# A change to a kernel

A Trainium2 kernel in raw Bass. Each change is traced through the code before it is run; then its result is given, and at the end why.

## The inputs

From the reference program:

~~~python
D_MODEL = 2048
BATCH = 1
SEQ = 512
DEPTH = 1
DEC_BATCH = 8
DEC_SEQ = 1
PAST_LEN = 4096
PAGE_SIZE = 128
N_GROUPS = 4
G_WIDTH = D_MODEL // N_GROUPS
A_CONV = 3
RET_HEADS = 4
RET_DK = G_WIDTH // RET_HEADS
RET_DV = G_WIDTH // RET_HEADS
RET_CHUNK = 128
ROPE_BASE = 10000.0
RWKV_HEAD = 64
RWKV_HEADS = G_WIDTH // RWKV_HEAD
W_LORA = 64
A_LORA = 64
G_LORA = 128
SHIFT_W = 3 * G_WIDTH + W_LORA + A_LORA + G_LORA
RWKV_GN_EPS = 64e-5
D_CONV = 31
N_MEM = 256
XA_HEADS = 4
XA_HD = D_MODEL // XA_HEADS
D_FF = 4 * D_MODEL
A_COLS = 3 * G_WIDTH
B_COLS = 4 * G_WIDTH
C_COLS = SHIFT_W
D_COLS = 2 * G_WIDTH
P_IN = A_COLS + B_COLS + C_COLS + D_COLS
EPS = 1e-6
kernel_name = 'hybrid_parallel_groups_decoder_step'
~~~

The reference program's inputs, by name, type and shape:

~~~text
x_prompt: float32 [1, 512, 2048]
x_sample: float32 [8, 1, 2048]
mem_prompt: float32 [1, 256, 2048]
state_conv_a: float32 [1, 8, 2, 512]
state_ret: float32 [1, 8, 4, 128, 128]
state_shift: float32 [1, 8, 1792]
state_wkv: float32 [1, 8, 8, 64, 64]
state_conv_d: float32 [1, 8, 30, 512]
cache_mem_k: float32 [1, 8, 256, 4, 512]
cache_mem_v: float32 [1, 8, 256, 4, 512]
g_mix: float32 [1, 2048]
w_in: float32 [1, 2048, 6400]
conv_a_w: float32 [1, 3, 512]
mu_c: float32 [1, 1792]
w0: float32 [1, 512]
w2: float32 [1, 64, 512]
a0: float32 [1, 512]
a2: float32 [1, 64, 512]
g2: float32 [1, 128, 512]
k_k: float32 [1, 512]
k_a: float32 [1, 512]
r_k: float32 [1, 512]
lnx_g: float32 [1, 512]
lnx_b: float32 [1, 512]
conv_d_w: float32 [1, 31, 512]
conv_d_b: float32 [1, 512]
ln_d_g: float32 [1, 512]
ln_d_b: float32 [1, 512]
w_out: float32 [1, 2048, 2048]
g_xa: float32 [1, 2048]
g_mem: float32 [1, 2048]
wq_x: float32 [1, 2048, 2048]
wk_x: float32 [1, 2048, 2048]
wv_x: float32 [1, 2048, 2048]
wo_x: float32 [1, 2048, 2048]
g_mlp: float32 [1, 2048]
w_up: float32 [1, 2048, 8192]
w_down: float32 [1, 8192, 2048]
g_final: float32 [2048]
~~~

## The kernel

This version passes the check below. Parts that the changes do not touch are left out, as marked.

~~~python
from contextlib import ExitStack
import numpy as np
import concourse.bass as bass
from concourse import mybir
F32 = mybir.dt.float32
F32R = mybir.dt.float32r
ACT = mybir.ActivationFunctionType
ALU = mybir.AluOpType
AX = mybir.AxisListType.X
P = 128
DM = 2048
KT = DM // P
# ... lines 13 to 15 left out
H2 = T // 2
# ... lines 17 to 31 left out
FB = 8
# ... lines 33 to 40 left out
UPG = FB * QT
DQ = KT // 4
GROUPS = UPG + FB * DQ
# ... lines 44 to 104 left out
CST = {}
# ... lines 106 to 113 left out
OFF_ACC = OFF_RSTD + T
OFF_SQ = OFF_ACC + T
OFF_STG = OFF_SQ + 2 * T
OFF_MISC = OFF_STG + 2 * T
OFF_Y = W_COLS - KT * T
# ... lines 119 to 123 left out
    def done(self, ins):
        self.n += 1
        ins.then_inc(self.sem, 1)
        self.eng.wait_ge(self.sem, self.base + self.n)
# ... lines 128 to 130 left out
def program(nc, A, O):
    ctx = ExitStack()
    with ctx:
        sems = {}
        def S(name):
            if name not in sems:
                sems[name] = ctx.enter_context(nc.semaphore(name))
            return sems[name]
        def at(kind, name):
            parts = ("x", "o", "m", "f") if kind in ("sq", "acc") else ("mem", "x", "y", "o", "a", "m")
            return parts.index(name) * (KT + (kind == "acc"))
# ... lines 142 to 149 left out
        ones, epst = (sb(n, [P, CST[n][1]]) for n in ("ones", "eps"))
# ... lines 151 to 173 left out
        sb("after", [P, 2 * FT * T - 2 * KT * NM])
        gp = ctx.enter_context(nc.psum_tensor("gp", [P, 2, 2, 512], F32))
        mp = ctx.enter_context(nc.psum_tensor("mp", [P, 4, 512], F32))
# ... lines 177 to 190 left out
        def pr(name, j):
            c = PRM[name][0] + j
            return prm[:, c:c + 1]
# ... lines 194 to 196 left out
        acc = wk(OFF_ACC, T)
        rstd = wk(OFF_RSTD, T)
        sq = wk(OFF_SQ, 2, T)
# ... lines 200 to 501 left out
        def b_dve(dve, h, step):
# ... lines 503 to 531 left out
            if step == 7:
# ... lines 533 to 536 left out
                for c in range(1, nrc):
                    mine(f"s{c - 1}")
                    V.scalar_tensor_tensor(out=b_s[:, c, :], in0=b_s[:, c - 1, :], scalar=gam[h] ** RC, in1=mp[:, 2, c * RC:(c + 1) * RC],
                                           op0=ALU.mult, op1=ALU.add).then_inc(updates, 1)
# ... lines 541 to 551 left out
            if step == 9:
                dve.wait_ge(products, ret(RET_PE, h, "mean"))
                mine("os")
                V.scalar_tensor_tensor(out=halves(b_o), in0=mp[:, 0:2, 0:H2], scalar=-1.0 / RC, in1=halves(b_o), op0=ALU.mult, op1=ALU.add).then_inc(updates, 1)
            if step == 10:
                dve.wait_ge(copies, ret(RET_ACT, h, "std"))
                V.reciprocal(b_t, b_t).then_inc(updates, 1)
# ... lines 559 to 579 left out
        def act_in(act, lane, u):
# ... lines 581 to 594 left out
            if u == 39:
                for j in range(GT):
                    act.wait_ge(S("norm_xc"), j + 1)
                    nc.scalar.activation(d_t[:, j, :], d_c[:, j, :], ACT.Square).then_inc(S("norm_sq"), 1)
# ... lines 599 to 743 left out
        def c_act(act, lane):
# ... lines 745 to 754 left out
            for n in range(2):
                act.wait_ge(S("c_turned"), n + 1)
                nc.scalar.activation(cs_T[:, 16 * n:16 * n + 16, :], w_banks[1][:, 2 * n:2 * n + 2, :].rearrange("p q (b j) -> p (q b) j", b=8),
                                     ACT.Copy).then_inc(S("c_t"), 1)
            def ahead(i):
# ... lines 760 to 763 left out
                nc.scalar.activation(g_iv, c_ld[:, :, ts], ACT.Exp, scale=-1.0).then_inc(S("wkv_gates"), 1)
            def main(i, z, step):
# ... lines 766 to 771 left out
                if step == 1:
                    act.wait_ge(products, nth(BY_PE, i, "bk"))
                    nc.scalar.activation(w_nat[z][:, 0:2, :, :], quarter(z, 0), ACT.Copy).then_inc(copies, 1)
                for l in range(1, LEVELS):
                    if step == 2 * l + 1:
                        act.wait_ge(products, nth(BY_PE, i, f"W{l}"))
                        nc.scalar.activation(w_W[z], quarter(z, 0, 0), ACT.Copy).then_inc(copies, 1)
                        if i == NCH - 1 and l < LEVELS - 1:
# ... lines 780 to 782 left out
                            for k in Y_ORDER[3 * l - 3:3 * l]:
                                nc.scalar.activation(xh[:, k, :], Y[:, k, :], ACT.Copy).then_inc(S("xh"), 1)
                if step == 12:
                    act.wait_ge(products, nth(BY_PE, i, "rhs"))
                    nc.scalar.activation(w_Y[z], quarter(z, 1, 0), ACT.Copy).then_inc(copies, 1)
                if step == 13:
                    act.wait_ge(products, nth(BY_PE, i, "sol"))
                    nc.scalar.activation(w_UD[z][:, 0, :, :], quarter(z, 0, 0), ACT.Copy, scale=-1.0).then_inc(copies, 1)
# ... lines 791 to 797 left out
            def square(j):
                act.wait_ge(S("norm_xc"), base("c", "xc") + j + 1)
                nc.scalar.activation(c_t[:, j, :], c_o[:, j, :], ACT.Square).then_inc(S("norm_sq"), 1)
            def root(j):
# ... lines 802 to 812 left out
        def c_pe(pe, early):
# ... lines 814 to 932 left out
            def var(j):
                pe.wait_ge(S("norm_sq"), base("c", "sq") + j + 1)
# ... lines 935 to 972 left out
        def c_dve(dve, lane):
# ... lines 974 to 1032 left out
            def main(i, z, step):
# ... lines 1034 to 1038 left out
                def both(m):
# ... lines 1040 to 1042 left out
                if step == 1:
                    dve.wait_ge(products, nth(BY_PE, i, "AB"))
                    V.tensor_tensor(AB, quarter(z, 2), both(m_lt[:, :]), ALU.mult).then_inc(updates, 1)
# ... lines 1046 to 1051 left out
                    V.tensor_tensor(RR, quarter(z, 3), both(m_le[:, :]), ALU.mult).then_inc(updates, 1)
# ... lines 1053 to 1069 left out
                if step == 13:
# ... lines 1071 to 1073 left out
                    V.tensor_tensor(x_dS, c_S, w_end[:, i % 4, :].unsqueeze(2).broadcast_to([P, GT, CH]), ALU.mult).then_inc(updates, 1)
                if step == 14:
# ... lines 1076 to 1079 left out
                    V.tensor_tensor(c_S, quarter(z, 2, 1), x_dS, ALU.add).then_inc(updates, 1)
            def with_bonus(i, z, step):
# ... lines 1082 to 1096 left out
                if step == 9 and i < GT:
                    dve.wait_ge(S("c_bonus"), 3 * i + 2)
                    V.tensor_scalar(Y[:, 8 + i, :], Y[:, 8 + i, :], pr("lnx_b", i), None, ALU.add).then_inc(S("c_bonus"), 1)
# ... lines 1100 to 1103 left out
            def center(j):
                dve.wait_ge(S("norm_mean"), base("c", "mean") + j + 1)
                V.scalar_tensor_tensor(out=halves(c_o[:, j, :]), in0=mp[:, 0:2, 0:H2], scalar=-1.0 / 64,
                                       in1=halves(c_o[:, j, :]), op0=ALU.mult, op1=ALU.add).then_inc(S("norm_xc"), 1)
            def scale(j):
# ... lines 1109 to 1111 left out
                V.scalar_tensor_tensor(out=c_o[:, j, :], in0=c_o[:, j, :], scalar=pr("lnx_g", j), in1=Y[:, 8 + j, :],
                                       op0=ALU.mult, op1=ALU.add).then_inc(S("c_sum"), 1)
# ... lines 1114 to 1127 left out
        def act_mix(act, lane):
            c_act(act, lane)
            for k in Y_ORDER[-GT:]:
                act.wait_ge(S("c_done"), k - 7)
                nc.scalar.activation(xh[:, k, :], Y[:, k, :], ACT.Copy).then_inc(S("xh"), 1)
# ... lines 1133 to 1136 left out
        HT = KT // 4
# ... lines 1138 to 1172 left out
        def act_exp(act, h):
            act.wait_ge(S("t_bias"), h + 1)
            for t in range(NT):
                nc.scalar.activation(p_r[:, t, :], mp[:, t // 2, (t % 2) * NM:(t % 2 + 1) * NM], ACT.Exp, scale=XA_SCALE,
                                     bias=p_m[:, 1, t:t + 1], accum_out=p_m[:, 2, t:t + 1]).then_inc(S("t_exp"), 1)
        def act_sample_exp(act, h):
            act.wait_ge(S("s_bias"), h + 1)
            nc.scalar.activation(s_r, mp[:, 3, 0:NM], ACT.Exp, scale=XA_SCALE, bias=s_m[:, 1:2],
# ... lines 1181 to 1269 left out
        def dve_back(dve, lane, h):
            dve.wait_ge(S("s_back"), h + 1)
            rows = mp[:, 2, :].rearrange("p (d j r) -> p d j r", d=HT, j=4)
            lane.done(nc.vector.tensor_copy(Y[:, h * HT:(h + 1) * HT, NP:NP + 4], rows[:, :, :, 0]))
            lane.tell(nc.vector.tensor_copy(Y[:, h * HT:(h + 1) * HT, NP + 4:NP + 8], rows[:, :, :, 1]), S("s_out"), h + 1)
        def dve_norm(dve, lane, h):
# ... lines 1276 to 1280 left out
            lane.done(V.reciprocal(p_m[:, 2, :], p_m[:, 2, :]))
            lane.tell(V.tensor_tensor(p_r, p_r, p_m[:, 2, :].unsqueeze(2).broadcast_to([P, NT, NM]), ALU.mult), S("t_norm"), h + 1)
# ... lines 1283 to 1289 left out
        def dve_sample_norm(dve, lane, h):
# ... lines 1291 to 1295 left out
            lane.done(V.reciprocal(s_m[:, 2:3], s_m[:, 2:3]))
# ... lines 1297 to 1334 left out
        D = wk(OFF_Y, KT * T).rearrange("p (d q m t n) -> p d q m t n", d=DQ, q=2, m=2, t=2)
        acc_f, rstd_f = wk(0, 2, H2), wk(T, 2, H2)
        sq_f = wk(2 * T, 2, 2, 2 * H2)
        sq_l = wk(6 * T, 2, 2, 2, H2)
        s_f = wk(10 * T, 2, T)
        u_landed = [S(f"u_landed{b}") for b in range(2)]
        u_first = [S(f"u_first{c}") for c in range(4)]
        landed_sem = raw_landed + [S("raw4_landed")]
# ... lines 1343 to 1348 stand in the diff
            if g < UPG:
                return len(EV_UP) * g + EV_UP.index(what) + 1
            return len(EV_UP) * UPG + len(EV_DOWN) * (g - UPG) + EV_DOWN.index(what) + 1
        def D_tile(k):
            return D[:, k // 4, k % 4 // 2, k % 2, :, :].rearrange("p t n -> p (t n)")
        def raw_of(r):
            return raw4[:, :] if r % DEEP == RING else raw[:, r % DEEP, :]
        def sums_of(n):
# ... lines 1357 to 1388 left out
        def _(sp):
# ... lines 1390 to 1418 left out
            for w in range(4 * KT):
# ... lines 1420 to 1423 left out
                if w == 8:
                    sp.wait_ge(S("xl"), KT + at("xl", "o"))
                    sp.wait_ge(S("ss"), 3)
# ... lines 1427 to 1443 left out
            for g in range(GROUPS):
                for a in (A11, A21, A22, A12):
# ... lines 1446 to 1462 left out
                    else:
                        f, dq = (g - UPG) // DQ, (g - UPG) % DQ
                        n = f * KT + 4 * dq + (a in (A21, A22))
# ... lines 1466 to 1470 left out
        def _(pool):
            pool.wait_ge(lo_ready, RING)
            for i in range(1, U_MLP // RING):
                if i == U_OUT // RING + 1:
                    pool.wait_ge(S("wkv_updates0"), nth(BY_DVE, NCH - 2, "S"))
                    pool.wait_ge(S("wkv_updates1"), nth(BY_DVE, NCH - 1, "S"))
                    for m, k in enumerate(Y_ORDER[:-GT]):
                        pool.wait_ge(S("xh"), at("xh", "y") + m + 1)
# ... lines 1479 to 1491 left out
            for dq in range(DQ):
                pool.wait_ge(S("u_stored0"), 32 * (UPG // 2))
                if dq:
                    pool.wait_ge(S("u_stored1"), 32 * (UPG // 2))
                nc.gpsimd.memset(D[:, dq, :, :, :, :], 0.0).then_inc(S("m_zero"), 1)
            for g in range(UPG, GROUPS - DQ):
                f, dq = (g - UPG) // DQ + 1, (g - UPG) % DQ
                pool.wait_ge(unit_done, U_MLP + SEVEN * g)
                for i in range(2 * dq, min(2 * dq + 2, SEVEN)):
                    u_load(f, i)
                if UPG < g <= UPG + DQ:
                    dq = g - UPG - 1
                    pool.wait_ge(m_evac, ev(UPG + dq, "d_fin"))
                    pool.wait_ge(S(f"x_spilled{dq}"), 32)
                    if dq:
# ... lines 1507 to 1512 stand in the diff
                pe.wait_ge(evac, t + 1)
                last_unit = len(units) - 1
                for q, (s, k0) in enumerate(units):
                    pe.wait_ge(lo_ready, u + (q + 1))
                    for kt in range(UK):
                        if ready is not None:
                            pe.wait_ge(ready, base + k0 + kt + 1)
# ... lines 1520 to 1538 left out
            def gemm_tile(name, n, t0, u0, moving=x_moving, cols=two, then=None, each=None):
                product(n + t0, n % 2, ((2 * (n % 2), 0), (2 * (n % 2) + 1, UK)), 2 * n + u0, moving, cols,
                        S("xl") if n == 0 else None, at("xl", name), then, each)
            def sum_squares(name, n, cols):
                pe.wait_ge(S("acc"), n + at("acc", name))
                for h, (c0, c1) in enumerate(cols):
                    last = nc.tensor.matmul(mp[:, h, 0:c1 - c0], ones[:, :], acc[:, c0:c1], start=True, stop=True)
# ... lines 1546 to 1567 left out
            def gram(k):
                for b in range(2):
                    rows = Mm[:, k, b * P:(b + 1) * P]
                    last = nc.tensor.matmul(mp[:, b, 0:P], rows, rows, start=(k == 0), stop=(k == KT - 1))
                if k == KT - 1:
                    last.then_inc(S("gram"), 1)
            def sum_diagonal(q):
                if q == 0:
                    pe.wait_ge(S("norm_consts"), 48)
                    pe.wait_ge(S("diagonal"), 1)
                    nc.tensor.matmul(mp[:, 0, 0:NM], ones[:, :], acc[:, 0:NM], start=True, stop=True).then_inc(S("ss"), 1)
            for n in range(2 * KT):
                gemm_tile("mem", n, 0, U_KV, m_moving, mem, then=sum_diagonal if n == 1 else None, each=gram if n == 0 else None)
                if n == KT + 4:
                    sum_squares("x", KT + 1, two).then_inc(S("ss"), 1)
# ... lines 1583 to 1590 left out
            def out_tile(n, i):
                k = Y_ORDER[i]
                q, kt = k // UK, k % UK
                pe.wait_ge(S("xl"), at("xl", "y") + i + 1)
# ... lines 1595 to 1612 left out
            for n in range(KT):
                gemm_tile("o", n, t0 + KT, U_Q, then=(lambda q, n=n: pe_attn(pe, 2 * (n - HT) + q)) if n >= HT else None)
                if n == 0:
                    sum_squares("o", KT + 1, two).then_inc(S("ss"), 1)
# ... lines 1617 to 1621 left out
            part(0, 0, 0, UK, at("xl", "a"))
            pe_probs(pe, 3)
            part(0, 1, 0, UK // 2, at("xl", "a"))
# ... lines 1625 to 1631 left out
            part(0, 1, UK // 2, UK, at("xl", "a")).then_inc(unit_done, 2)
# ... lines 1633 to 1643 left out
            def seven_up(g):
                z = g % 2
                for i, bank in enumerate((pa(z), pc_(z), pb(z), pd(z), pc_(z), pa(z), pd(z))):
                    pe.wait_ge(S("m_lo"), SEVEN * g + i + 1)
                    if g == 0:
                        pe.wait_ge(S("xl"), at("xl", "m") + i + 1)
# ... lines 1650 to 1653 left out
                    if i == 1 and g == 1:
                        pe.wait_ge(S("root"), 5)
                    if i == 1 and g >= 2:
                        pe.wait_ge(m_evac, ev(g - 2, "cross"))
                    if i == 2 and g >= 2:
                        pe.wait_ge(m_evac, ev(g - 2, "u2"))
                    if i == 4:
                        pe.wait_ge(m_evac, ev(g, "w"))
                    if i == 5:
                        pe.wait_ge(S("m_t"), g + 1)
                    if i == 6:
                        pe.wait_ge(m_evac, ev(g, "c22"))
                    chain(g, i, bank, 0, UK, xs_hi[i], xs_lo[i], i < 4).then_inc(unit_done, 1)
                    if g == 0 and i == 3:
                        pe.wait_ge(S("acc"), KT + 1 + at("acc", "m"))
                        for h, (c0, c1) in enumerate(two):
                            last = nc.tensor.matmul(mp[:, 2 + h, 0:H2], ones[:, :], acc[:, c0:c1], start=True, stop=True)
                        last.then_inc(S("ss"), 1)
            def seven_down(g):
                d = g - UPG
                f, dq = d // DQ, d % DQ
                for i, bank in enumerate((two_a, two_c, two_b, two_d, two_c, two_a, two_d)):
# ... lines 1676 to 1678 left out
                    elif dq == 0 and i == 0:
                        pe.wait_ge(u_landed[f % 2], 16 * SEVEN * ((f + 1) // 2))
                    if i == 0:
                        pe.wait_ge(S("m_a"), UPG)
                        if d:
                            pe.wait_ge(m_evac, ev(g - 1, "a_fin"))
                    if i == 1:
                        pe.wait_ge(m_evac, ev(g - 1, "c_fin" if d else "cross"))
                    if i == 2:
                        pe.wait_ge(m_evac, ev(g - 1, "u2"))
                    if i == 3 and d:
                        pe.wait_ge(m_evac, ev(g - 1, "d_fin"))
                    if i == 4:
                        pe.wait_ge(m_evac, ev(g, "w"))
                    if i == 5:
                        pe.wait_ge(S("m_t"), g + 1)
# ... lines 1695 to 1711 stand in the diff
            def split(i, ubase, s):
                act.wait_ge(raw_landed[s], i * 16 + 16 * (ubase // RING + 1))
                if not (isinstance(i, int) and ubase + RING * i < RING):
                    act.wait_ge(unit_done, i * RING + (ubase + s - (RING - 1)))
                nc.scalar.activation(hi[:, s, :], raw[:, s, :], ACT.Copy).then_inc(hi_ready, 1)
            def squares_and_hi(name, src, n, g, do_sq=True):
                for k in range(KT):
                    if k >= 2 and do_sq:
                        act.wait_ge(S("acc"), k + at("acc", name))
                    if do_sq:
                        nc.scalar.activation(sq[:, k % 2, 0:n], src(k), ACT.Square).then_inc(S("sq"), 1)
                    sc = pr(g, k) if g else 1.0
                    nc.scalar.activation(xh[:, k, 0:n], src(k), ACT.Copy, scale=sc).then_inc(S("xh"), 1)
            def root(k, n, mean, cols, to):
                act.wait_ge(S("ss"), k)
                for h, (c0, c1) in enumerate(cols):
                    ins = nc.scalar.activation(to[:, c0:c1], mp[:, h, 0:c1 - c0], ACT.Sqrt, scale=1.0 / mean, bias=epst[:, 0:1])
                    if h < len(cols) - 1:
                        lane.done(ins)
                lane.tell(ins, S("root"), k)
# ... lines 1732 to 1735 left out
            for n, t in (("eps", epst), ("ident", ident), ("ones", ones)):
# ... lines 1737 to 1739 left out
            nc.scalar.activation(sq[:, 0, 0:1], stg[:, 0, 0:1], ACT.Sqrt)
            act.wait_ge(S("prm_loaded"), 16)
            for k in range(KT):
                if k % 4 == 0:
                    act.wait_ge(S(f"mem_loaded{k // 4}"), 16)
                nc.scalar.activation(mh[:, k, :], Mm[:, k, :], ACT.Copy, scale=pr("g_mem", k)).then_inc(S("xh"), 1)
# ... lines 1746 to 1750 left out
            for n in range(2 * KT):
                split(n // 2, U_KV + RING, 2 * (n % 2))
                split(n // 2, U_KV + RING, 2 * (n % 2) + 1)
                if n == 0:
                    act.wait_ge(S("norm_consts"), 48)
                    root(1, NM, DM, ((0, NM),), rstd)
                if n == KT + 6:
                    root(2, T, DM, two, rstdx)
# ... lines 1759 to 1762 left out
                if n < KT:
# ... lines 1764 to 1767 left out
                    nc.scalar.activation(xh[:, n, :], X[:, n, :], ACT.Copy, scale=pr("g_mix", n)).then_inc(S("xh"), 1)
                    if n >= 2:
                        act.wait_ge(S("acc"), n + at("acc", "x"))
                    nc.scalar.activation(sq[:, n % 2, :], X[:, n, :], ACT.Square).then_inc(S("sq"), 1)
            turned_store(KT - 1)
            act.wait_ge(S("xl"), at("xl", "y"))
# ... lines 1774 to 1783 left out
            def hi_of_x(k, g):
                nc.scalar.activation(xh[:, k, :], X[:, k, :], ACT.Copy, scale=pr(g, k)).then_inc(S("xh"), 1)
            def residual(t0, u0, name, g, after):
                for n in range(KT):
# ... lines 1788 to 1795 left out
                    act.wait_ge(S("acc"), n + 1 + at("acc", name))
                    nc.scalar.activation(sq[:, n % 2, :], X[:, n, :], ACT.Square).then_inc(S("sq"), 1)
# ... lines 1798 to 1803 left out
            root(3, T, DM, two, rstd)
            def hi_of_y(h):
                act.wait_ge(S("t_out"), HT * (h + 1))
                act.wait_ge(S("s_out"), h + 1)
                for k in range(h * HT, (h + 1) * HT):
                    nc.scalar.activation(xh[:, k, :], Y[:, k, :], ACT.Copy).then_inc(S("xh"), 1)
# ... lines 1810 to 1821 left out
            def load_back(c):
                act.wait_ge(S("xl"), at("xl", "a") + 4 * c + 4)
# ... lines 1824 to 1827 left out
            def m_hi(n):
                g, i = n // SEVEN, n % SEVEN
                if n >= SEVEN * GROUPS:
# ... lines 1831 to 1836 left out
                nc.scalar.activation(hi_of(n), source(n), ACT.Copy).then_inc(hi_ready, 1)
            def x_hi(i):
                nc.scalar.activation(xs_hi[i], xs_from[i], ACT.Copy).then_inc(S("xh"), 1)
            def square_and_scale(n):
                act.wait_ge(evac, T_O + n + 3)
                nc.scalar.activation(G4[:, n, :], R[:, n, :], ACT.Copy, scale=pr("g_mlp", n)).then_inc(S("gs"), 1)
                act.wait_ge(S("acc"), n + 1 + at("acc", "m"))
                nc.scalar.activation(sq[:, n % 2, :], R[:, n, :], ACT.Square).then_inc(S("sq"), 1)
# ... lines 1845 to 1860 left out
            def hid_square(g):
                z = g % 2
                act.wait_ge(S("m_relu"), g + 1)
                nc.scalar.activation(F[:, z, 0:4, :], F[:, z, 0:4, :], ACT.Square).then_inc(S("m_sq"), 1)
            def u_hi(g):
# ... lines 1866 to 1869 left out
                nc.scalar.activation(uh[:, g % 2, :, :], F[:, g % 2, 1:8, :], ACT.Copy).then_inc(S("m_uhi"), 1)
# ... lines 1871 to 1876 left out
            def first_copy(g):
                act.wait_ge(unit_done, U_MLP + SEVEN * g + 1)
                if g < UPG:
                    if g:
                        act.wait_ge(m_evac, ev(g - 1, "cross"))
                    nc.scalar.activation(u2[:, 0, :], pa(g % 2), ACT.Copy).then_inc(S("m_t"), 1)
                else:
                    act.wait_ge(m_evac, ev(g - 1, "cross" if g == UPG else "du"))
                    nc.scalar.activation(u2, two_a, ACT.Copy).then_inc(S("m_t"), 1)
            def last_copy(g):
                act.wait_ge(unit_done, U_MLP + SEVEN * g + 6)
                if g >= 2:
                    act.wait_ge(S(f"u_stored{g % 2}"), 32 * (g // 2))
# ... lines 1890 to 1895 stand in the diff
            x_hi(3)
            first_copy(0)
            m_hi(4)
            act.wait_ge(S("xl"), at("xl", "m") + 1)
            x_hi(4)
            m_hi(5)
            act.wait_ge(S("xl"), at("xl", "m") + 5)
            x_hi(5)
            m_hi(6)
            act.wait_ge(S("xt"), 4)
            act.wait_ge(S("ss"), 4)
            act.wait_ge(S("x_spilled3"), 32)
            for h in range(2):
                nc.scalar.activation(rsw[:, 1 - h, :], mp[:, 2 + h, 0:H2], ACT.Sqrt, scale=1.0 / DM, bias=epst[:, 0:1]).then_inc(S("root"), 1)
# ... lines 1910 to 1913 left out
            m_hi(9)
            for g in range(1, GROUPS):
                n = SEVEN * g
                m_hi(n + 3)
                first_copy(g)
                m_hi(n + 4)
                if g <= UPG:
                    hid_square(g - 1)
# ... lines 1922 to 1927 stand in the diff
                    u_store(g - 1)
                m_hi(n + 8)
                if g < UPG:
# ... lines 1931 to 1944 stand in the diff
                nc.scalar.activation(sq_l[:, t, :, :, :], D[:, last, :, :, t, :], ACT.Square).then_inc(S("sq"), 1)
                act.wait_ge(S("sq"), at("sq", "f") + DQ + 1 - t)
                for k in range(4 * last, KT):
                    nc.scalar.activation(D_tile(k)[:, H2 * t:H2 * t + H2], D_tile(k)[:, H2 * t:H2 * t + H2], ACT.Copy,
# ... lines 1949 to 1957 stand in the diff
            act.wait_ge(S("stored1"), 16 * (2 * KT + 8) // 2 + 16)
        @block.vector
        def _(dve):
            lane = Lane(dve, S("dve_lane"))
            nc.vector.memset(stg[:, 0, 0:1], 0.0).then_inc(evac, 2)
            nc.vector.memset(stg[:, 0, 1:2], 0.0).then_inc(S("stored0"), 16)
            nc.vector.memset(stg[:, 1, 0:1], 0.0).then_inc(S("stored1"), 16)
            dve.wait_ge(evac, 2)
# ... lines 1966 to 1968 left out
            def accumulate(name, k, n):
                dve.wait_ge(S("sq"), (k + 1) + at("sq", name))
                dve.wait_ge(S("acc"), (k + 1) + at("acc", name))
                nc.vector.tensor_tensor(acc[:, 0:n], acc[:, 0:n], sq[:, k % 2, 0:n], ALU.add).then_inc(S("acc"), 1)
            def lows(name, src, n, g, do_sq=True):
                if do_sq:
                    nc.vector.memset(acc[:, 0:n], 0.0).then_inc(S("acc"), 1)
                for k in range(KT):
                    dve.wait_ge(S("xh"), (k + 1) + at("xh", name))
                    if g:
                        nc.vector.scalar_tensor_tensor(out=xl[:, k, 0:n], in0=src(k), scalar=pr(g, k), in1=xh[:, k, 0:n].bitcast(F32),
# ... lines 1980 to 1984 left out
            def invert(k, n, r):
                dve.wait_ge(S("root"), k)
                lane.done(nc.vector.reciprocal(r[:, 0:n], r[:, 0:n]))
            def stage_tile(n, t0, u0, cols, scale):
# ... lines 1989 to 1993 left out
                if cols == NM:
                    nc.vector.tensor_tensor(stg[:, s, 0:NM], gp[:, s, 0, 0:NM], scale[:, 0:NM], ALU.mult).then_inc(evac, 1)
                else:
                    nc.vector.tensor_tensor(halves(stg[:, s, :]), gphalf(s), halves(scale[:, :]), ALU.mult).then_inc(evac, 1)
# ... lines 1998 to 2002 left out
            for k in range(KT):
                dve.wait_ge(S("xh"), k + 1)
                nc.vector.scalar_tensor_tensor(out=ml[:, k, :], in0=Mm[:, k, :], scalar=pr("g_mem", k), in1=mh[:, k, :].bitcast(F32),
# ... lines 2006 to 2012 left out
            nc.vector.tensor_tensor(acc[:, 0:NM].rearrange("p (b t) -> p b t", b=2), mp[:, 0:2, 0:P], over(ident[:, :], 2, P),
                                    ALU.mult).then_inc(S("diagonal"), 1)
            invert(1, NM, rstd)
            nc.vector.memset(acc[:, :], 0.0).then_inc(S("acc"), 1)
            for n in range(2 * KT):
# ... lines 2018 to 2020 left out
                if n < KT:
                    dve.wait_ge(S("xh"), n + 1 + at("xh", "x"))
                    nc.vector.scalar_tensor_tensor(out=xl[:, n, :], in0=X[:, n, :], scalar=pr("g_mix", n), in1=xh[:, n, :].bitcast(F32),
# ... lines 2024 to 2038 left out
            dve.wait_ge(S("xl"), at("xl", "y") + KT - GT)
            for i, k in enumerate(Y_ORDER):
                if i >= KT - GT:
                    dve.wait_ge(S("xh"), at("xh", "y") + i + 1)
                    nc.vector.tensor_tensor(xl[:, k, :], Y[:, k, :], xh[:, k, :].bitcast(F32), ALU.subtract).then_inc(S("xl"), 1)
            dve.wait_ge(S("x_again"), 32)
            def low_of_x(name, k, g):
                dve.wait_ge(S("xh"), (k + 1) + at("xh", name))
                nc.vector.scalar_tensor_tensor(out=xl[:, k, :], in0=X[:, k, :], scalar=pr(g, k), in1=xh[:, k, :].bitcast(F32),
                                               op0=ALU.mult, op1=ALU.subtract).then_inc(S("xl"), 1)
            def residual(u0, name, g):
                nc.vector.memset(acc[:, :], 0.0).then_inc(S("acc"), 1)
                for n in range(KT):
# ... lines 2052 to 2058 left out
                    nc.vector.tensor_tensor(x, gphalf(n % 2), x, ALU.add).then_inc(evac, 1)
# ... lines 2060 to 2065 left out
            def low_of_y(h):
                for k in range(h * HT, (h + 1) * HT):
                    dve.wait_ge(S("xh"), (k + 1) + at("xh", "a"))
# ... lines 2069 to 2092 left out
            V.memset(acc[:, :], 0.0).then_inc(S("acc"), 1)
            def add_residual(n):
# ... lines 2095 to 2098 left out
                V.tensor_tensor(x, gphalf(n % 2), x, ALU.add).then_inc(evac, 1)
            def m_sum(g, i):
                n = SEVEN * g + i
                if g >= GROUPS:
                    return
                low_slot_free(dve, n)
                if i == 1:
                    landed(dve, g, A21)
                    landed(dve, g, A22)
                    a, b, op = raw_of(4 * g + A21), raw_of(4 * g + A22), ALU.add
# ... lines 2109 to 2119 left out
            def m_low(n):
                if n >= SEVEN * GROUPS:
# ... lines 2122 to 2126 left out
            def x_low(i):
                dve.wait_ge(S("xh"), at("xh", "m") + i + 1)
                V.tensor_tensor(xs_lo[i], xs_from[i], xs_hi[i].bitcast(F32), ALU.subtract).then_inc(S("xl"), 1)
            def u_two(g):
# ... lines 2131 to 2133 left out
                V.tensor_tensor(u2[:, 0, :], pb(z), u2[:, 0, :], ALU.add).then_inc(m_evac, 1)
                dve.wait_ge(m_evac, ev(g, "u2"))
                V.tensor_tensor(w_c, u2[:, 0, :], pc_(z), ALU.subtract).then_inc(m_evac, 1)
            def c_22(g):
                z = g % 2
                dve.wait_ge(unit_done, U_MLP + SEVEN * g + 4)
                dve.wait_ge(m_evac, ev(g, "w"))
# ... lines 2141 to 2144 left out
                V.tensor_tensor(F[:, z, 2, :], w_c, pd(z), ALU.subtract).then_inc(m_evac, 1)
            def c_cross(g):
                z = g % 2
                dve.wait_ge(unit_done, U_MLP + SEVEN * g + 7)
                V.tensor_tensor(F[:, z, 0:2, :], u2[:, 0:1, :].broadcast_to([P, 2, H2]), mp[:, 2 * z:2 * z + 2, 0:H2],
                                ALU.subtract).then_inc(m_evac, 1)
            def relu_scale(g):
                z = g % 2
                dve.wait_ge(m_evac, ev(g, "cross"))
                dve.wait_ge(S("m_a"), g + 1)
                f4 = F[:, z, 0:4, :].rearrange("p (a b) n -> p a (b n)", a=2)
                V.scalar_tensor_tensor(out=f4, in0=f4, scalar=0.0, in1=rsw.rearrange("p b n -> p (b n)").unsqueeze(1).broadcast_to([P, 2, T]),
                                       op0=ALU.max, op1=ALU.mult).then_inc(S("m_relu"), 1)
            def u_sums(g):
                z = g % 2
                dve.wait_ge(S("m_sq"), g + 1)
                V.tensor_tensor(F[:, z, 4:6, :], F[:, z, 2:4, :], F[:, z, 0:1, :].broadcast_to([P, 2, H2]), ALU.subtract).then_inc(S("m_usum"), 1)
                dve.wait_ge(S("m_usum"), 4 * g + 1)
                V.tensor_tensor(F[:, z, 6, :], F[:, z, 5, :], F[:, z, 2, :], ALU.add).then_inc(S("m_usum"), 1)
# ... lines 2164 to 2169 left out
            def D_part(g, m, t):
                return D[:, (g - UPG) % DQ, :, m, t, :]
            def d_fin(g):
                dve.wait_ge(unit_done, U_MLP + SEVEN * g + 7)
                dve.wait_ge(m_evac, ev(g, "du"))
                V.tensor_tensor(D_part(g, 1, 0), D_part(g, 1, 0), two_d, ALU.subtract).then_inc(m_evac, 1)
            def c_mid(g):
                dve.wait_ge(unit_done, U_MLP + SEVEN * g + 2)
                if g < UPG + DQ:
                    dve.wait_ge(S("m_zero"), g - UPG + 1)
                elif g < UPG + 2 * DQ:
                    dve.wait_ge(S("x_added"), 16 * (g - UPG - DQ + 1))
                if g >= UPG + DQ:
                    dve.wait_ge(m_evac, ev(g - DQ, "c22"))
                V.tensor_tensor(D_part(g, 1, 1), D_part(g, 1, 1), two_c, ALU.subtract).then_inc(m_evac, 1)
            def d_u2(g):
                dve.wait_ge(unit_done, U_MLP + SEVEN * g + 3)
                dve.wait_ge(S("m_t"), g + 1)
                V.tensor_tensor(u2, two_b, u2, ALU.add).then_inc(m_evac, 1)
                dve.wait_ge(m_evac, ev(g, "u2"))
                dve.wait_ge(m_evac, ev(g, "w"))
                if g >= UPG + DQ:
                    dve.wait_ge(m_evac, ev(g - DQ, "d_fin"))
                three = D[:, (g - UPG) % DQ, :, :, :, :].rearrange("p q m t n -> p q (m t) n")[:, :, 1:4, :]
                V.tensor_tensor(three, three, u2.unsqueeze(2).broadcast_to([P, 2, 3, H2]), ALU.add).then_inc(m_evac, 1)
            def d_mid(g):
                dve.wait_ge(unit_done, U_MLP + SEVEN * g + 4)
                dve.wait_ge(m_evac, ev(g, "du"))
                V.tensor_tensor(D_part(g, 1, 1), D_part(g, 1, 1), two_d, ALU.subtract).then_inc(m_evac, 1)
            def c_fin(g):
                dve.wait_ge(unit_done, U_MLP + SEVEN * g + 5)
                dve.wait_ge(m_evac, ev(g, "du"))
                V.tensor_tensor(D_part(g, 0, 1), D_part(g, 0, 1), two_c, ALU.subtract).then_inc(m_evac, 1)
            def a_fin(g):
                dve.wait_ge(unit_done, U_MLP + SEVEN * g + 6)
                if g >= UPG + DQ:
                    dve.wait_ge(m_evac, ev(g - DQ, "a_fin"))
                V.tensor_tensor(D_part(g, 0, 0), D_part(g, 0, 0), two_a, ALU.add).then_inc(m_evac, 1)
            def add_squares(dq):
                dve.wait_ge(S("sq"), at("sq", "f") + dq + 1)
                lane.tell(V.tensor_tensor(s_f, sq_f[:, 0, :, :], sq_f[:, 1, :, :], ALU.add), S("m_final"), dq + 1)
                both = acc_f.rearrange("p t n -> p (t n)")
                if dq == 0:
# ... lines 2213 to 2232 stand in the diff
            m_sum(0, 1)
            m_low(0)
            dve.wait_ge(S("gs"), UK)
            dve.wait_ge(unit_done, U_O + 31)
            V.tensor_tensor(t_new, g_half[0][0], g_half[0][1], ALU.subtract).then_inc(S("xt"), 1)
            x_low(0)
            m_sum(0, 2)
            x_low(1)
# ... lines 2241 to 2245 left out
            V.tensor_tensor(t_two, t_three, g_half[0][0], ALU.add).then_inc(S("xt"), 1)
# ... lines 2247 to 2268 left out
            dve.wait_ge(S("root"), 5)
            lane.done(V.reciprocal(rsw, rsw))
# ... lines 2271 to 2289 left out
            for g in range(UPG, GROUPS):
# ... lines 2291 to 2295 left out
                else:
                    d_fin(g - 1)
# ... lines 2298 to 2305 left out
                d_u2(g)
                m_low(n + 6)
                if g == UPG:
                    u_low(g - 1)
                d_mid(g)
                m_low(n + 7)
                m_sum(g + 1, 1)
                c_fin(g)
# ... lines 2314 to 2328 stand in the diff
    a = np.asarray(a)
    a = a.reshape(a.shape[:-1] + (a.shape[-1] // P, P))
    return np.moveaxis(np.moveaxis(a, -1, 0), -1, 1)
def _untile(a):
    a = np.moveaxis(np.moveaxis(a, 1, -1), 0, -1)
    return a.reshape(a.shape[:-2] + (-1,))
def _units(w, k_tiles):
    k, n = w.shape
    u = w.reshape(k_tiles // UK, UK, P, n // P, P).transpose(3, 0, 2, 1, 4)
    return u.reshape(-1, P, UK * P)
def _layout(i):
# ... lines 2340 to 2345 left out
    prm["g_final"] = _tiles(i["g_final"])
# ... lines 2347 to 2395 left out
~~~

## The check

Each version is built for the chip and then run in the instruction-level simulator with its race detector on. The run must end, and the outputs must be finite and agree with the reference within bounds. A version can fail by a data race, a semaphore race, a deadlock, NaN or inf, wrong values, a read of memory that it has not written, or a refusal by the build. The simulator fills memory that was never written with NaN and refuses most reads of bytes that still belong to an earlier tile.

## Change 1, to the kernel above

~~~diff
--- before.py
+++ after.py
@@ -1343,6 +1343,7 @@
         landed_base = [16 * (U_MLP // RING)] * RING + [0]
         T_O = 2 * KT + IN_T + 2 * KT
         m_evac = S("m_evac")
+        pool_steps = S("m_zero")
         EV_UP = ("u2", "w", "c22", "cross")
         EV_DOWN = ("w", "u2", "du", "c22", "c_fin", "a_fin", "d_fin")
         def ev(g, what):
@@ -1507,6 +1508,19 @@
                         pool.wait_ge(S("x_added"), 16 * dq)
                     pool.dma_start(D[:, dq, :, :, :, :].rearrange("p q m t n -> p (q m) (t n)"), xt[:, 4 * dq:4 * dq + 4, :],
                                    accum_op=ALU.add, max_dma_last_dim=4 * T).then_inc(S("x_added"), 16)
+            both = acc_f.rearrange("p t n -> p (t n)")
+            pool.wait_ge(S("acc"), at("acc", "f") + 1)
+            pool.wait_ge(S("sq"), at("sq", "f") + DQ - 1)
+            nc.gpsimd.tensor_tensor(s_f, sq_f[:, 0, :, :], sq_f[:, 1, :, :], ALU.add).then_inc(pool_steps, 1)
+            pool.wait_ge(pool_steps, DQ + 1)
+            nc.gpsimd.tensor_tensor(s_f[:, 0, :], s_f[:, 0, :], s_f[:, 1, :], ALU.add).then_inc(pool_steps, 1)
+            pool.wait_ge(pool_steps, DQ + 2)
+            nc.gpsimd.tensor_tensor(both, both, s_f[:, 0, :], ALU.add).then_inc(S("acc"), 1)
+            for t in (1, 0):
+                pool.wait_ge(S("acc"), at("acc", "f") + 5 - t)
+                pool.wait_ge(S("m_gf"), 4 * DQ + 4 * (1 - t))
+                rows = D[:, DQ - 1, :, :, t, :].rearrange("p q m n -> p (q m) n")
+                nc.gpsimd.tensor_tensor(rows, rows, rstd_f[:, t:t + 1, :].broadcast_to([P, 4, H2]), ALU.mult).then_inc(pool_steps, 1)
         @block.tensor
         def _(pe):
             def product(t, par, units, u, moving, cols, ready=None, base=0, then=None, each=None):
@@ -1695,17 +1709,22 @@
                     if i == 6:
                         pe.wait_ge(m_evac, ev(g, "c22"))
                     for q in range(2):
+                        if g == GROUPS - 1 and i == 6 and q == 1:
+                            pe.wait_ge(m_evac, ev(g, "c_fin"))
+                            pe.wait_ge(S("acc"), at("acc", "f") + 3)
+                            nc.tensor.matmul(mp[:, 1, 0:H2], ones[:, :], acc_f[:, 1, :], start=True, stop=True).then_inc(S("ss"), 1)
                         last = chain(g, i, bank[:, q, :], QT * q, QT, ub[:, f % 2, UPOS[i], 0, :, :], ub[:, f % 2, UPOS[i], 1, :, :], i < 4)
                     last.then_inc(unit_done, 1)
             for g in range(UPG):
                 seven_up(g)
             for g in range(UPG, GROUPS):
                 seven_down(g)
-            for h in (1, 0):
-                pe.wait_ge(S("acc"), at("acc", "f") + 2 - h)
-                if h == 1:
-                    pe.wait_ge(m_evac, ev(GROUPS - 1, "c_fin"))
-                nc.tensor.matmul(mp[:, h, 0:H2], ones[:, :], acc_f[:, h, :], start=True, stop=True).then_inc(S("ss"), 1)
+            nc.tensor.matmul(mp[:, 0, 0:H2], ones[:, :], acc_f[:, 0, :], start=True, stop=False)
+            pe.wait_ge(S("sq"), at("sq", "f") + DQ + 1)
+            for q in range(2):
+                for m in range(2):
+                    last = nc.tensor.matmul(mp[:, 0, 0:H2], ones[:, :], sq_l[:, 0, q, m, :], start=False, stop=q + m == 2)
+            last.then_inc(S("ss"), 1)
         @block.scalar
         def _(act):
             lane = Lane(act, S("act_lane"))
@@ -1890,6 +1909,16 @@
                 else:
                     act.wait_ge(S(f"x_spilled{g}"), 32)
                 nc.scalar.activation(F[:, g % 2, 3, :], pa(g % 2), ACT.Copy).then_inc(S("m_a"), 1)
+            def final_square(g):
+                dq = g - 1 - (GROUPS - DQ)
+                act.wait_ge(m_evac, ev(g - 1, "d_fin"))
+                if dq:
+                    act.wait_ge(S("m_final"), dq)
+                nc.scalar.activation(sq_f, D[:, dq, :, :, :, :].rearrange("p q m t n -> p q m (t n)"), ACT.Square).then_inc(S("sq"), 1)
+            def final_gains(dq):
+                act.wait_ge(S("sq"), at("sq", "f") + dq + 1)
+                for k in range(4 * dq, 4 * dq + 4):
+                    nc.scalar.activation(D_tile(k), D_tile(k), ACT.Copy, scale=pr("g_final", k)).then_inc(S("m_gf"), 1)
             act.wait_ge(S("xt"), 3)
             x_hi(2)
             m_hi(3)
@@ -1922,6 +1951,8 @@
                 m_hi(n + 5)
                 if g <= UPG:
                     u_hi(g - 1)
+                if g == GROUPS - 1:
+                    final_square(g)
                 m_hi(n + 6)
                 m_hi(n + 7)
                 if g <= UPG:
@@ -1931,14 +1962,9 @@
                     last_copy(g)
                 m_hi(n + 9)
                 if g > GROUPS - DQ:
-                    dq = g - 1 - (GROUPS - DQ)
-                    act.wait_ge(m_evac, ev(g - 1, "d_fin"))
-                    if dq:
-                        act.wait_ge(S("m_final"), dq)
-                    nc.scalar.activation(sq_f, D[:, dq, :, :, :, :].rearrange("p q m t n -> p q m (t n)"), ACT.Square).then_inc(S("sq"), 1)
-                    act.wait_ge(S("sq"), at("sq", "f") + dq + 1)
-                    for k in range(4 * dq, 4 * dq + 4):
-                        nc.scalar.activation(D_tile(k), D_tile(k), ACT.Copy, scale=pr("g_final", k)).then_inc(S("m_gf"), 1)
+                    if g < GROUPS - 1:
+                        final_square(g)
+                    final_gains(g - 1 - (GROUPS - DQ))
             last = DQ - 1
             for t, what in ((1, "c_fin"), (0, "d_fin")):
                 act.wait_ge(m_evac, ev(GROUPS - 1, what))
@@ -1949,9 +1975,14 @@
                                          scale=pr("g_final", k)).then_inc(S("m_gf"), 1)
                 act.wait_ge(S("ss"), 6 - t)
                 nc.scalar.activation(rstd_f[:, t, :], mp[:, t, 0:H2], ACT.Sqrt, scale=1.0 / DM, bias=epst[:, 0:1]).then_inc(S("root"), 1)
+                act.wait_ge(S("acc"), at("acc", "f") + 5 - t)
+                nc.scalar.activation(mp[:, t, 0:H2], rstd_f[:, t, :], ACT.Copy).then_inc(S("root"), 1)
             for t in (1, 0):
-                for c in range(4):
-                    act.wait_ge(S("y_final"), 4 * (1 - t) + c + 1)
+                for c in (0, 1, 3, 2):
+                    if c == 3:
+                        act.wait_ge(pool_steps, DQ + 4 - t)
+                    else:
+                        act.wait_ge(S("y_final"), 3 * (1 - t) + c + 1)
                     act.dma_start(O["y_t"][:, 4 * c:4 * c + 4, H2 * t:H2 * t + H2], D[:, c, :, :, t, :].rearrange("p q m n -> p (q m) n")).then_inc(S("y_stored"), 16)
             act.wait_ge(S("y_stored"), 128)
             act.wait_ge(S("stored0"), 16 * (2 * KT + 8) // 2 + 16)
@@ -2213,20 +2244,23 @@
                     lane.done(V.tensor_tensor(both, s_f[:, 0, :], s_f[:, 1, :], ALU.add))
                     return
                 lane.done(V.tensor_tensor(s_f[:, 0, :], s_f[:, 0, :], s_f[:, 1, :], ALU.add))
-                lane.done(V.tensor_tensor(both, both, s_f[:, 0, :], ALU.add))
+                V.tensor_tensor(both, both, s_f[:, 0, :], ALU.add).then_inc(S("acc"), 1)
             def add_half(t):
+                dve.wait_ge(S("acc"), at("acc", "f") + 2)
                 dve.wait_ge(S("sq"), at("sq", "f") + DQ + 1 - t)
                 s2 = s_f[:, t, :].rearrange("p (m n) -> p m n", m=2)
                 lane.done(V.tensor_tensor(s2, sq_l[:, t, 0, :, :], sq_l[:, t, 1, :, :], ALU.add))
                 lane.done(V.tensor_tensor(s2[:, 0, :], s2[:, 0, :], s2[:, 1, :], ALU.add))
                 V.tensor_tensor(acc_f[:, t, :], acc_f[:, t, :], s2[:, 0, :], ALU.add).then_inc(S("acc"), 1)
+            def invert_half(t):
+                dve.wait_ge(S("root"), 8 - 2 * t)
+                V.reciprocal(rstd_f[:, t, :], rstd_f[:, t, :]).then_inc(S("acc"), 1)
             def finish_half(t):
-                dve.wait_ge(S("root"), 7 - t)
-                lane.done(V.reciprocal(rstd_f[:, t, :], rstd_f[:, t, :]))
-                for c in range(DQ):
-                    dve.wait_ge(S("m_gf"), 4 * (c + 1) if c < DQ - 1 else 4 * DQ + 4 * (1 - t))
+                dve.wait_ge(S("root"), 9 - 2 * t)
+                for c in range(DQ - 1):
+                    dve.wait_ge(S("m_gf"), 4 * (c + 1))
                     rows = D[:, c, :, :, t, :].rearrange("p q m n -> p (q m) n")
-                    V.tensor_tensor(rows, rows, rstd_f[:, t:t + 1, :].broadcast_to([P, 4, H2]), ALU.mult).then_inc(S("y_final"), 1)
+                    V.tensor_tensor(rows, rows, mp[:, t:t + 1, 0:H2].broadcast_to([P, 4, H2]), ALU.mult).then_inc(S("y_final"), 1)
             for n in range(KT - 1):
                 add_residual(n)
                 accumulate("m", n, T)
@@ -2314,15 +2348,15 @@
                 m_sum(g + 1, 2)
                 m_low(n + 8)
                 if g == GROUPS - 1:
-                    add_squares(DQ - 2)
                     add_half(1)
                 a_fin(g)
                 m_sum(g + 1, 3)
                 if g > GROUPS - DQ and g < GROUPS - 1:
                     add_squares(g - 1 - (GROUPS - DQ))
+            invert_half(1)
             d_fin(GROUPS - 1)
-            add_half(0)
             finish_half(1)
+            invert_half(0)
             finish_half(0)
 _COLS = {"A": (0, 1536), "B": (1536, 3584), "C": (3584, 5376), "D": (5376, 6400)}
 def _tiles(a):
~~~

### Trace

1. The hunks in order.
   - `pool_steps` aliases `S("m_zero")`.
   - Pool tail: sums `sq_f` of dq=2 into `s_f`, adds into `both` (`acc_f`), and scales `D[:, DQ-1]` by `rstd_f`. Semaphores `acc`, `sq`, `m_gf`, `pool_steps`.
   - PE: the half-1 ones-matmul into `mp[:,1]` moves inside the last group's i=6, q=1. The half-0 sum becomes five matmuls into `mp[:,0]`, four of them over `sq_l[:,0]`.
   - ACT: `final_square`/`final_gains` split out. At g=GROUPS-1 the square comes earlier.
   - ACT tail: copies `rstd_f` back into `mp[:,t]`; stores go in order (0,1,3,2).
   - DVE: `add_squares` increments `acc`, `add_half` waits on it, `invert_half` is new, and `finish_half` reads `mp` for three chunks only.
   - DVE tail: `add_squares(DQ-2)` and `add_half(0)` go; `invert_half(1)` comes before `d_fin`.

2. Shared count `m_zero`. DQ = 16//4 = 4, so the memsets leave 4. `c_mid` waits for at most 4. Pool's two sums make 5 and 6, matching `pool_steps, DQ + 1` and `DQ + 2`. The scales make 7 (t=1) and 8 (t=0). ACT waits `DQ + 4 - t`: 7, then 8. Every increment is Pool's own, and the earlier sums are waited on before the scales. Before the sums, `c_mid` needed all four memsets, and the `acc` wait lies downstream of that.

3. Count `acc`, with base B = at("acc","f"). The DVE loop calls `add_squares` for g = GROUPS-3 and GROUPS-2, so dq = 0 and 1. The dq=0 path returns through `lane.done` without touching `acc`; dq=1 gives B+1. Pool waits `+ 1` and gives B+2. `add_half(1)` waits `+ 2` and gives B+3. `invert_half(1)` gives B+4 and `invert_half(0)` B+5. PE waits B+3; ACT and Pool wait `5 - t`, that is B+4 and B+5. Could two engines increment in either order? No: Pool's increment sits behind B+1 and DVE's next behind B+2.

4. Hazards on `s_f`, `sq_f` and `acc_f`. DVE's last dq=1 use of `s_f` and `both` is the instruction that posts B+1, so Pool starts after it. Pool's three steps read each other's output, and consecutive Pool instructions are not a barrier between cores according to the Trainium skill; here a wait stands before each dependent step. `sq_f` for dq=2 is written by ACT after `m_final` 2, which follows the dq=1 read, and Pool waits `sq` base+3. `add_half(1)` reuses `s_f[:,1]` after B+2, by which time Pool's reads are over. Offsets: `acc_f` 0..T, `rstd_f` T..2T, `sq_f` 2T..6T, `sq_l` 6T..10T, `s_f` 10T..12T. These are disjoint.

5. Counts `root`, `ss`, `sq`. Root stands at 5 after `rsw`. ACT then gives 6 (Sqrt t=1), 7 (Copy t=1), 8 and 9. `invert_half` waits 8-2t: 6, then 8. `finish_half` waits 9-2t: 7, then 9. `ss` is 4 before; the mid-chain matmul makes 5 and the last of the five makes 6, matching `6 - t`. `sq`: three final squares, then t=1 gives 4 and t=0 gives 5. PE's `DQ + 1` is 5, so all of `sq_l[:,0]` is written before the four matmuls.

6. Numbers of the half-0 sum. `acc_f[:,0]` holds dq 0 to 2, visible because PE already waited B+3. The four `[P,H2]` slices of `sq_l[:,0]` cover q and m. The first matmul has `start=True`, the rest `False`, and stop falls at q=m=1. The same quantity as the removed `add_half(0)` comes out. The operands come from the `wk` region, as `acc_f` did; the definition of `wk` is left out.

7. PSUM: does the early matmul clear a live bank? At i=6, q=0 has finished its `two_d` chain and q=1 has not begun. The Trainium skill states that `first_mm` clears only the bank written, so a different bank is unaffected. PE waits `ev(g, "c_fin")` first, and the removed code used that same event to free `mp[:,1]`. For `mp[:,0]` the definition of `two_c` is left out. In the up phase `c_cross` reads `mp[:, 2z:2z+2]`, and `two_c` in seven_down waits for "cross" on entry, whereas `two_a` waits on `m_a` and `two_b` on "u2". That fits `two_c` as the pair `mp[:,0:2]` and `two_d` as the other mp pair. If `two_d` held `mp[:,0]`, the opening matmul would lack a `d_fin` wait; the printed lines do not show such a layout.

8. PSUM collisions in the tail. ACT reads `mp[:,1]` after `ss` 5 and writes it after B+4. DVE reads it after root 7. Meanwhile PE is on `mp[:,0]`, or on `two_d` at q=1, different banks. For t=0, ACT's Copy comes after `ss` 6 and B+5, and DVE reads after root 9. No two engines share a bank unordered. The Copy writes fp32 to PSUM, which ScalarE may do, and `finish_half` has one PSUM input and one SBUF input, within VectorE's limit. Pool's operands are all SBUF.

9. Deadlock: `invert_half(1)` now stands before `d_fin(GROUPS-1)`. It needs root 6, hence `ss` 5, hence PE mid-chain, hence `c_fin` and B+3. `c_fin` and `add_half(1)` come earlier in the DVE queue. B+3 needs Pool (`sq` base+3, B+1) and ACT's t=1 square, which needs only `c_fin`. `a_fin` needs unit 6, posted by PE before i=6. PE does not wait for `d_fin` there. After root 6 DVE posts B+4, ACT copies, PE finishes unit 7 and `d_fin` runs. Then `finish_half(1)` needs root 7 and `m_gf` 12, both from ACT before its `d_fin` wait. `invert_half(0)` needs root 8, reached after `d_fin`. No cycle.

10. ACT's earlier `final_square(GROUPS-1)`: could its `d_fin(g-1)` wait block `m_hi(n+6)` that DVE needs first? DVE runs `d_fin(g-1)` before `d_u2(g)`, and `m_low(n+6)` only after `d_u2`. `m_hi` through n+5 is already issued. The `m_final` 2 post is at the end of DVE's GROUPS-2 iteration, whose own `final_square` stays at ACT's GROUPS-2 iteration. It closes, with the left-out lines 2291-2295 before `d_fin` unseen.

11. Output chunk 3. Pool's scale waits `m_gf` 16 for t=1 and 20 for t=0. ACT's gains give 12 from dq 0 to 2, then 4 per half, so 16 and 20. `m_gf` 16 follows the t=1 square and the `c_fin` wait, and DVE's later `a_fin`/`d_fin` touch only t=0 parts. `y_final` counts three per half: waits 1,2,3, then 4,5,6. Eight stores make 128. Each store waits for its own producer.

12. Weighing: no certain fault was found. The riskiest new access is the opening matmul into `mp[:,0]` without a `d_fin` wait. It is covered by `pe.wait_ge(m_evac, ev(g, "c_fin"))` provided `two_c` is `mp[:,0:2]`, as the entry waits indicate. Next is the half-1 cycle through PE, ACT and DVE, which unwinds because `d_fin` is not needed for unit 7. The forecast is a pass, with a PSUM race as the residual risk.

Verdict before the run: it passes the check (chance of passing: 82 in 100).

### Result

The version passed the check. It also gave the right result on a Trainium2 chip.

## Why change 1 passed

A near version failed with a data race:

~~~text
PsumBankConflict: PSUM bank conflict (core 0): DVE READ(mp) and the earlier Activation READ(mp) both use PSUM bank 5, partitions 0-31, and nothing orders them: the earlier instruction is Activation instruction #1376 and engine DVE is only synchronized with Activation instructions through #1375.
Prior Instruction I-32176 : ACT Activation wait:S[acc]>=55 out=[dt.float32@work_set+780:[[38400, 128], [1, 260]]] in=[dt.float32@mp_set+512:[[2048, 128], [1, 260]], 0, 1, 0] func=ActivationFunctionType.Copy  update:S[root]++1
[cut]
~~~

From that version to this one:

~~~diff
--- before.py
+++ after.py
@@ -1518,5 +1518,5 @@
             nc.gpsimd.tensor_tensor(both, both, s_f[:, 0, :], ALU.add).then_inc(S("acc"), 1)
             for t in (1, 0):
-                pool.wait_ge(S("root"), 9 - 2 * t)
+                pool.wait_ge(S("acc"), at("acc", "f") + 5 - t)
                 pool.wait_ge(S("m_gf"), 4 * DQ + 4 * (1 - t))
                 rows = D[:, DQ - 1, :, :, t, :].rearrange("p q m n -> p (q m) n")
@@ -1977,5 +1977,5 @@
                 nc.scalar.activation(rstd_f[:, t, :], mp[:, t, 0:H2], ACT.Sqrt, scale=1.0 / DM, bias=epst[:, 0:1]).then_inc(S("root"), 1)
                 act.wait_ge(S("acc"), at("acc", "f") + 5 - t)
-                nc.scalar.activation(rstd_f[:, t, :], mp[:, t, 0:H2], ACT.Copy).then_inc(S("root"), 1)
+                nc.scalar.activation(mp[:, t, 0:H2], rstd_f[:, t, :], ACT.Copy).then_inc(S("root"), 1)
             for t in (1, 0):
                 for c in (0, 1, 3, 2):
@@ -2255,7 +2255,7 @@
             def invert_half(t):
                 dve.wait_ge(S("root"), 8 - 2 * t)
-                V.reciprocal(mp[:, t, 0:H2], rstd_f[:, t, :]).then_inc(S("acc"), 1)
+                V.reciprocal(rstd_f[:, t, :], rstd_f[:, t, :]).then_inc(S("acc"), 1)
             def finish_half(t):
-                dve.wait_ge(S("acc"), at("acc", "f") + 5 - t)
+                dve.wait_ge(S("root"), 9 - 2 * t)
                 for c in range(DQ - 1):
                     dve.wait_ge(S("m_gf"), 4 * (c + 1))
~~~

The tightest place is PSUM bank 5, `mp[:, 1]`, in the tail. After `invert_half(1)` posts `acc` 55 (`at("acc", "f")` is 3·17 = 51, plus 4), ACT runs its Copy into `mp[:, t, 0:H2]`, and DVE then multiplies three chunks of rows from that bank. The line that keeps them apart is `dve.wait_ge(S("root"), 9 - 2 * t)`: for t=1 it asks for 7, the count that the Copy itself posts. The Sqrt posts only 6.

In the near version the reciprocal wrote `mp` and ACT copied it out to `rstd_f`. DVE's `finish_half` waited on `acc` +4, which DVE had posted itself and which also releases ACT. Its last knowledge of ACT was the Sqrt. The message says so: synchronized "through #1375" while the Copy is #1376, with `wait:S[acc]>=55`, both reading bank 5. The Trainium skill on PSUM states the rule: two engines on one bank and quadrant collide, read against read included.

Reversing the Copy lets Pool and ACT both read `rstd_f` in SBUF after +4, while DVE touches the bank only after the Copy. For t=0 the same wait asks for 9.

The trace in hindsight. The forecast was right. Step 8 decided it: "DVE reads it after root 7", and root 7 is the Copy's own increment. Recounted, `acc` 52 to 56, `root` 6 to 9, `ss` 5 and 6, `pool_steps` 5 to 8, `m_gf` 16 and 20 and eight stores agree with the code.

Step 7 has an unsound inference, repeated in step 12: "That fits `two_c` as the pair `mp[:,0:2]`". `UPG` is a multiple of `FB = 8`, so the last up group has z=1 and its `c_cross` reads `mp[:,2:4]`. The better sign was the removed wait on "c_fin" before the `mp[:, 1]` matmul. The layout is left out; the clean run settles that the early matmuls meet no live bank. Step 10 also rested partly on left-out lines.

To carry over. When a result is passed between engines through a PSUM bank, check that the second engine's wait covers the first engine's last access to that bank, reads included, and is not met by a count that merely released that access.
